# A change to a kernel

A Trainium2 kernel in raw Bass. Each change is traced through the code before it is run; then its result is given, and at the end why.

## The inputs

From the reference program:

~~~python
D_MODEL = 1024
BATCH = 1
SEQ = 128
DEPTH = 2
DEC_BATCH = 1
DEC_SEQ = 512
PAST_LEN = 128
GRID_W = 64
N_MIXERS = 2
N_DA = (DEPTH + 1) // 2
N_ML = DEPTH // 2
DA_HEADS = 8
DA_DK = 64
DA_DV = 2 * DA_DK
DA_QK = DA_HEADS * 2 * DA_DK
DA_V = DA_HEADS * DA_DV
ML_HEADS = 4
ML_DK = D_MODEL // 2 // ML_HEADS
ML_DV = D_MODEL // ML_HEADS
ML_QK = ML_HEADS * ML_DK
ML_V = ML_HEADS * ML_DV
ML_GATES = 2 * 2 * ML_HEADS
ML_IN = 2 * ML_QK + 2 * ML_V + ML_GATES
ML_CHUNK = 64
CONV_W = 3
D_FF = 2816
Q_BLOCK = 128
ROPE_THETA = 10000.0
ALPHA = (2 * DEPTH) ** 0.25
BETA = (8 * DEPTH) ** -0.25
EPS = 1e-5
kernel_name = 'hybrid_diffattn_mlstm_dit_step'
~~~

The reference program's inputs, by name, type and shape:

~~~text
x_prompt: float32 [1, 128, 1024]
x_sample: float32 [1, 512, 1024]
c: float32 [1, 1024]
cache_k: float32 [1, 1, 128, 8, 2, 64]
cache_v: float32 [1, 1, 128, 8, 128]
state_C: float32 [1, 1, 2, 4, 128, 256]
state_n: float32 [1, 1, 2, 4, 128]
state_m: float32 [1, 1, 2, 4]
c_ctx: float32 [1024]
ada_w: float32 [2, 1024, 6144]
ada_b: float32 [2, 6144]
ln_g: float32 [2, 2, 1024]
ln_b: float32 [2, 2, 1024]
da_w_qkv: float32 [1, 1024, 3072]
da_lam: float32 [1, 4, 64]
da_subln: float32 [1, 128]
da_w_o: float32 [1, 1024, 1024]
ml_w_in: float32 [1, 1024, 3088]
ml_conv_w: float32 [1, 3, 1024]
ml_conv_b: float32 [1, 1024]
ml_b_gate: float32 [1, 16]
ml_norm_w: float32 [1, 4, 256]
ml_w_out: float32 [1, 1024, 1024]
ffn_w_up: float32 [2, 1024, 5632]
ffn_conv_w: float32 [2, 3, 5632]
ffn_conv_b: float32 [2, 5632]
ffn_w_down: float32 [2, 2816, 1024]
~~~

## The kernel

This version passes the check below. Parts that the changes do not touch are left out, as marked.

~~~python
import math
from contextlib import ExitStack
import numpy as np
import concourse.bass as bass
from concourse import mybir
F32 = mybir.dt.float32
F32R = mybir.dt.float32r
ALU = mybir.AluOpType
ACT = mybir.ActivationFunctionType
AX = mybir.AxisListType
P = 128
D = 1024
KT = D // P
CTX, LAT = 128, 512
PAST = 128
C0, L0 = 0, CTX
TP = CTX + LAT
HALF = TP // 2
DFF = 2816
GH = DFF // P // 2
WMAX = GH * P
DA_HEADS, DK = 8, 64
ML_HEADS, MDK, MDV = 4, 128, 256
# ... lines 24 to 27 left out
LAM_INIT = 0.8 - 0.6 * math.exp(-0.3 * 0)
QSCALE = DK ** -0.5
# ... lines 30 to 35 stand in the diff
RUN = 7
PAD = 30
# ... lines 38 to 52 left out
U_QKV = 0
U_WO = U_QKV + 3 * DA_HEADS
# ... lines 55 to 69 left out
PART = {1: ((HALF, TP, 1),), 0: ((C0, L0, 0), (L0, HALF, 1))}
PIECES = ((0, 0, L0, 0, 0), (0, L0, HALF, L0, 1), (1, 0, HALF, HALF, 1))
SPANS = ((C0, C0 + CTX, 0), (L0, L0 + LAT, 1))
def _turn_uses():
    order = []
# ... lines 75 to 87 stand in the diff
def _ml_uses():
    order = [("a", 0), ("a", 1), ("g", 0)]
    for h in range(ML_HEADS):
        if h:
            order += [("a", 2 * h + 1), ("t", 5 * h - 1)]
        order += [("k", h), ("t", 5 * h)]
# ... lines 94 to 105 left out
    if what in "qk":
# ... lines 107 to 112 left out
def hybrid_step(nc, a, o):
    ctx = ExitStack()
    with ctx:
        def sb(name, shape, dt=F32, scope=ctx):
            return scope.enter_context(nc.sbuf_tensor(name, shape, dt))
        def ps(name, shape, scope=ctx):
            return scope.enter_context(nc.psum_tensor(name, shape, F32))
        def sem(name):
            return ctx.enter_context(nc.semaphore(name))
# ... lines 122 to 137 left out
        nst = sb("nst", [P, 2, ML_HEADS])
        mst = sb("mst", [P, 1])
# ... lines 140 to 148 stand in the diff
            fus = [sb(f"fus{k}", [P, TP], F32, s) for k in range(2)]
            fcv = [sb(f"fcv{k}", [P, TP], F32, s) for k in range(2)]
# ... lines 151 to 153 left out
            with ExitStack() as g:
                wnh = [sb(f"wnh{k}", [P, D], F32R, g) for k in range(2)]
# ... lines 156 to 176 stand in the diff
            Ah = sb("Ah", [P, 5, LAT], F32R, s)
            Al = sb("Al", [P, 5, LAT], F32R, s)
# ... lines 179 to 184 stand in the diff
            lamp = sb("lamp", [P, 2, DK], F32, s)
        with ExitStack() as s:
# ... lines 187 to 215 left out
            with ExitStack() as g:
# ... lines 217 to 219 left out
            hO = sb("hO", [P, 2, TP], F32, s)
            sig = sb("sig", [P, 2, TP], F32, s)
# ... lines 222 to 227 stand in the diff
            st_va = ps("st_va", [P, 2, 512], s)
        with ExitStack() as s:
            pspare = ps("pspare", [P, 2, 512], s)
            pmod = [ps(f"pmod{k}", [P, 4, 2 * RUN], s) for k in range(2)][::-1]
            prow = [ps(f"prow{k}", [P, 512], s) for k in range(2)]
        with ExitStack() as s:
            pspare2 = ps("pspare2", [P, 2, 512], s)
            pfrow = ps("pfrow", [P, 512], s)
# ... lines 236 to 244 left out
        vec_in, const_in, rope_in, ckv_in, swapped = (
            sem(n) for n in ("vec_in", "const_in", "rope_in", "ckv_in", "swapped"))
        w_landed = [sem(f"w_landed{k}") for k in range(2)]
        w_hi, w_lo = sem("w_hi"), sem("w_lo")
        mlast_done = sem("mlast_done")
        part_used, part_hi, part_lo = sem("part_used"), sem("part_hi"), sem("part_lo")
        tile_done = sem("tile_done")
        pj_copied = sem("pj_copied")
        pj_added = sem("pj_added")
        aw_landed = [sem(f"aw_landed{k}") for k in range(AS)]
        xin = [sem(f"xin{j}") for j in range(KT)]
# ... lines 256 to 261 stand in the diff
        row_copied, row_turned = sem("row_copied"), sem("row_turned")
        cond_ready, cond_padded, ones_ready = sem("cond_ready"), sem("cond_padded"), sem("ones_ready")
        h32_ready, h_hi, h_ready = sem("h32_ready"), sem("h_hi"), sem("h_ready")
        o_ready, x_ready = sem("o_ready"), sem("x_ready")
        mu_done, musq_ready, sq_ready, ss_ready, va_done, var_ready, rstd_ready, rstd_psum, xn_ready = (
            sem(n) for n in ("mu_done", "musq_ready", "sq_ready", "ss_ready", "va_done", "var_ready", "rstd_ready",
                             "rstd_psum", "xn_ready"))
        half_done, half_added, sx_half, ss_half, hh_hi, hh_lo = (
            sem(n) for n in ("half_done", "half_added", "sx_half", "ss_half", "hh_hi", "hh_lo"))
        conv_ready, silu_ready, prod_ready, g_hi, g_ready = (
            sem(n) for n in ("conv_ready", "silu_ready", "prod_ready", "g_hi", "g_ready"))
        out_done, y_ready = sem("out_done"), sem("y_ready")
        lam_prod, lam_exp = sem("lam_prod"), sem("lam_exp")
        sc_done, nmax_ready, exp_ready, att_ready = (sem(n) for n in ("sc_done", "nmax_ready", "exp_ready", "att_ready"))
        t_full, t_free = sem("t_full"), sem("t_free")
        at_hi = sem("at_hi")
        roped, qk_hi, qk_ready, v_hi = (sem(n) for n in ("roped", "qk_hi", "qk_ready", "v_hi"))
        kv_out = [sem("k_out"), sem("v_out")]
        ck_split, sc_part = sem("ck_split"), sem("sc_part")
        ckc_hi = sem("ckc_hi")
        o_full, o_free, osq_ready, onorm, rms_ready = (
            sem(n) for n in ("o_full", "o_free", "osq_ready", "onorm", "rms_ready"))
        (wg_in, wg_clear, tri_in, wgh_ready, wg_ready, g_done, g_copied, ax_ready, ln_ready, lf_ready, a_ready, gm_ready, gx_ready,
         gq_ready, ab_ready, mt_full, mt_free, ms_done, ma_ready, mk_ready, me_ready, mat_hi, mo_full, mo_free,
         msq_ready, mrstd, mconv, msilu, mq_hi, ml_split, mc_hi, c0_in, c0_split, mv_full, mv_hi, mv_lo, c_out, mout_done, sig_ready) = (
            sem(n) for n in (
# ... lines 288 to 291 left out
        block = ctx.enter_context(nc.Block())
# ... lines 293 to 298 left out
        def _(sp):
            sp.dma_start(vec[:, :], a["vecs"]).then_inc(vec_in, 16)
            sp.dma_start(ident[:, :], a["mats"][:, 0]).then_inc(const_in, 16)
            def load(src, pair, k, width, first=False):
                if not first:
                    sp.wait_ge(w_lo, 2 * pair + k - 1)
                sp.dma_start(wraw[k][:, 0:width], src).then_inc(w_landed[k], 16)
            def load_ada(units):
                for u in units:
                    if u >= AS:
                        sp.wait_ge(aw_used, u - AS + 1)
                    sp.dma_start(awr[u % AS][:, :, :].rearrange("p a n -> p (a n)"), a["w_ada"][u]).then_inc(aw_landed[u % AS], 16)
            def load_block(n, first=False):
                for k in range(FS):
                    if not first:
                        sp.wait_ge(fw_used, 4 * n + k - 3)
# ... lines 315 to 321 stand in the diff
                loop(sp, n // 2, body)
            def load_pair(w, base, i, width, at):
# ... lines 324 to 330 stand in the diff
                for b in range(P // half):
                    c = b ^ 1
                    sp.dma_start(sx[half * b:half * (b + 1), 0:LAT], h32t[half * c:half * (c + 1), w, L0:L0 + LAT]).then_inc(swapped, 16)
            load_ada(range(11))
            load_qkv(0)
            load_qkv(1)
            load_ada(range(11, 16))
            for j in range(KT):
# ... lines 339 to 357 stand in the diff
                    b = base + half * (2 * GH + KT)
                    at = (2 * layer + half) * 2 * GH
                    if layer:
                        load_run(a["w_up"], b, 2 * GH, D, at=at)
                    else:
                        for i in range(3):
                            load_pair(a["w_up"], b, i, D, at)
                        if half == 0:
                            sp.wait_ge(tile_done, b + 2)
# ... lines 367 to 374 left out
            sp.dma_start(wgf[:, :, :], a["w_gate"]).then_inc(wg_in, 16)
            sp.dma_start(trm[:, :, :], a["mats"][:, 4:6]).then_inc(tri_in, 16)
# ... lines 377 to 380 left out
            sp.dma_start(o["state_n"], nst[:, :, :].rearrange("p d h -> p (d h)")).then_inc(out_done, 16)
            for d in range(2):
                sp.dma_start(o["state_m"][4 * d:4 * d + 4].rearrange("(a c) -> a c", c=1), mst[32 * d:32 * d + 4, :]).then_inc(out_done, 16)
            for i, c in enumerate(HALVES):
                for n, j in enumerate(ORDER if i else range(KT)):
                    sp.wait_ge(y_ready, KT * i + n + 1)
                    sp.dma_start(o["yT"][:, j, cols_of(c)], X[:, j, cols_of(c)]).then_inc(out_done, 16)
# ... lines 388 to 392 left out
        def _(pool):
# ... lines 394 to 508 left out
        def _(pe):
            mm = nc.tensor.matmul
# ... lines 511 to 535 left out
            def first_pair(pair, ready, base, inst, js=FULL, reads=((), ())):
                for j in js:
                    pe.wait_ge(h_hi, KT * inst + j + 1)
                    for k in range(2):
                        tile(pair, k, [j], pairs=2, read=reads[k], terms=(0, 1))
# ... lines 541 to 548 stand in the diff
                        g = 32 * ((2 * kp + r) % 4)
                        last = mm(out[g:g + 32, :], conds[:, 2 * kp + r, PAD - 2 * b:PAD - 2 * b + 32], bufs[u % len(bufs)][:, r, :],
                                  start=(b == 0 and kp < 2), stop=(b == n - 1 and kp >= 2))
# ... lines 552 to 566 stand in the diff
                    last = mm(pfmod[:, q, :], frow[:, q * P:(q + 1) * P], pick[:, :], start=True, stop=True)
                last.then_inc(frow_turned, 1)
            def mean_stats(n, i):
# ... lines 570 to 573 left out
                mm(st_mu[:, c, 0:HALF], mean_w[:, :], sx[:, cols_of(c)], start=True, stop=True).then_inc(mu_done, 1)
            def square_stats(n, i):
                c = HALVES[i]
                pe.wait_ge(ss_half, 2 * n + i + 1)
                mm(st_va[:, c, 0:HALF], mean_w[:, :], ss[:, cols_of(c)], start=True, stop=True).then_inc(va_done, 1)
# ... lines 579 to 608 left out
            def ffn(layer, base, n):
                for half in range(2):
# ... lines 611 to 620 left out
                        up(1)
                    if layer:
# ... lines 623 to 630 stand in the diff
                        up(9)
                        ffn_turn(half)
# ... lines 633 to 649 left out
            pe.wait_ge(cond_padded, 1)
# ... lines 651 to 653 left out
            def qkv(v, ks):
                tile(v // 2, v % 2, ks)
            def scores(h, st):
# ... lines 657 to 661 left out
                if i == 4:
                    pe.wait_ge(qk_ready, 2 * h + 2)
# ... lines 664 to 677 left out
                last.then_inc(sc_done, 1)
            def t_wait(use):
                if use > 0:
                    pe.wait_ge(t_free, use)
            def turn(h, st):
                idx = 5 * h + st
                pe.wait_ge(att_ready, idx + 1)
                t_wait(USE["t", idx])
                for c in range(1 if st == 0 else 5):
                    last = nc.tensor.transpose(psT[:, :, :].rearrange("p a b -> p (a b)")[:, c * P:(c + 1) * P],
                                               pr[idx % 2][:, 0, c * P:(c + 1) * P], ident[:, :])
# ... lines 689 to 695 stand in the diff
                    last = mm(psO[:, 0:CTX], v_[par][:, 5, :], t_[:, :], start=(n == 0), stop=(n == 2))
                last.then_inc(o_full, 1)
            def values_lat(h):
                par = h % 2
                pe.wait_ge(t_free, USE["t", 5 * h + 4] + 1)
                pe.wait_ge(o_free, 2 * h + 1)
                for c in range(5):
                    for n, (v_, t_) in enumerate(((Vh, Ah), (Vh, Al), (Vl, Ah))):
                        last = mm(psO[:, :], v_[par][:, c, :], t_[:, c, :], start=(c == 0 and n == 0),
                                  stop=(c == 4 and n == 2))
                last.then_inc(o_full, 1)
            def rms(h):
                pe.wait_ge(osq_ready, h + 1)
                t_wait(USE["r", h])
                for c in range(2):
# ... lines 711 to 717 stand in the diff
                    last = nc.tensor.transpose(psT[:, :, :].rearrange("p a b -> p (a b)")[:, c * P:(c + 1) * P],
# ... lines 719 to 794 stand in the diff
                for j in ks:
                    pe.wait_ge(h_hi, KT + j + 1)
                    tile(U_WO // 2, k, [j], pairs=2, read=(pj_added, 2), terms=(0, 1))
                    pe.wait_ge(o_ready, j + 1)
                    tile(U_WO // 2, k, [j], pairs=2, terms=(2,))
# ... lines 800 to 920 left out
            def m_head(h):
                prev, last = h > 0, h + 1 == ML_HEADS
# ... lines 923 to 1024 left out
        def _(act):
# ... lines 1026 to 1031 left out
            def evac(pair, k, dst, pairs=1):
                act.wait_ge(tile_done, 2 * pair + k + 1)
                nc.scalar.copy(dst.rearrange("p (a b) -> p a b", a=2), pj[k if pairs == 2 else 0][:, :, 0:HALF]
                               ).then_inc(pj_copied, 1)
# ... lines 1036 to 1156 left out
            def build(j):
# ... lines 1158 to 1163 left out
                nc.scalar.copy(Hh[:, j, :], h32[j % 2][:, :]).then_inc(h_hi, 1)
# ... lines 1165 to 1169 left out
            def load_cache(h):
                if h > 0:
                    act.wait_ge(ck_split, h)
                act.dma_start(ckv[:, 0, :], a["cache_kT"][h]).then_inc(ckv_in, 16)
                act.dma_start(ckv[:, 1, :], a["cache_v"][h]).then_inc(ckv_in, 16)
            def exps(h, st):
                idx = 5 * h + st
                act.wait_ge(nmax_ready, idx + 1)
                w = CTX if st == 0 else LAT + PAST
                for m in range(2):
                    last = fn(pr[idx % 2][:, m, 0:w], psS[:, 640 * m:640 * m + w], ACT.Exp, bias=sm[:, 2 + m:3 + m],
                              scale=QSCALE, accum_out=sm[:, 4 + m:5 + m])
                last.then_inc(exp_ready, 1)
            def turned(h, st):
                act.wait_ge(t_full, USE["t", 5 * h + st] + 1)
                if st == 0:
                    nc.scalar.copy(Aph[:, :], psT[:, 0, 0:CTX]).then_inc(at_hi, 1)
                else:
                    i = QT[st]
                    nc.scalar.copy(Ah[:, :, i * P:(i + 1) * P], psT[:, :, :].rearrange("p a b -> p (a b)")[:, 0:5 * P].rearrange(
                        "p (c q) -> p c q", c=5)).then_inc(at_hi, 1)
            def unit_split(v, guard=True):
                split(v // 2, v % 2, guard=guard)
# ... lines 1193 to 1205 stand in the diff
                act.dma_start(o_[n], dst[:, C0:C0 + CTX]).then_inc(kv_out[which], 16)
            def q_hi(n):
                act.wait_ge(roped, 2 * n + 1)
                nc.scalar.copy(Qh[n % 2][:, :], h32[0][:, :]).then_inc(qk_hi, 1)
            def cache_hi(n):
                act.wait_ge(ckv_in, 32 * (n + 1))
                nc.scalar.copy(Kh[n % 2][:, L0 + LAT:KW], ckv[:, 0, :])
                nc.scalar.copy(Vh[n % 2][:, 4, :], ckv[:, 1, :]).then_inc(ckc_hi, 1)
            def k_hi(n):
                act.wait_ge(roped, 2 * n + 2)
                nc.scalar.copy(Kh[n % 2][:, 0:L0 + LAT], h32[1][:, 0:L0 + LAT]).then_inc(qk_hi, 1)
            def values_hi(h):
                act.wait_ge(t_full, USE["v", h] + 1)
                t = psT[:, :, :].rearrange("p a b -> p (a b)")[:, 0:5 * P].rearrange("p (c q) -> p c q", c=5)
                nc.scalar.copy(Vh[h % 2][:, 0:4, :], t[:, 0:4, :])
                nc.scalar.copy(Vh[h % 2][:, 5, :], t[:, 4, :]).then_inc(v_hi, 1)
            def output_hi(src, done, tiles, per=1):
                for j in tiles:
                    act.wait_ge(done, j // per + 1)
                    nc.scalar.copy(Hh[:, j, :], src[:, j, :]).then_inc(h_hi, 1)
            def o_out(h, span, w):
                act.wait_ge(o_full, 2 * h + w + 1)
                nc.scalar.copy(O32[:, h, span[0]:span[1]], psO[:, 0:span[1] - span[0]]).then_inc(o_free, 1)
            def o_square(h):
                act.drain()
                fn(ss[:, :], O32[:, h, :], ACT.Square).then_inc(osq_ready, 1)
            def rms(h):
                act.wait_ge(t_full, USE["r", h] + 1)
                fn(rs[:, :, :], psT[:, :, 0:HALF], ACT.Ln, scale=1.0 / P, bias=EPS).then_inc(t_free, 1)
# ... lines 1235 to 1284 stand in the diff
            load_cache(0)
            copy_q(0)
            copy_kv(0, 0, h32[1])
            unit_split(2)
# ... lines 1289 to 1299 stand in the diff
            o_square(DA_HEADS - 1)
            rms(DA_HEADS - 1)
            part_split(U_WO, 0)
            output_hi(O32, onorm, (KT - 1,))
            acc_tiles(U_WO, 0, D, parted=True)
# ... lines 1305 to 1400 left out
            def m_head(h):
                prev, last = h > 0, h + 1 == ML_HEADS
# ... lines 1403 to 1508 left out
        def _(dve):
# ... lines 1510 to 1512 left out
            def add_bias(pm, t0, n):
                pm4 = pm[:, :, 0:2 * n].rearrange("p q (b m) -> p b q m", m=2)
                m4 = mods[:, t0:t0 + 4 * n, :].rearrange("p (b q) m -> p b q m", q=4)
                b4 = vec[:, V_ADAB + t0:V_ADAB + t0 + 4 * n].rearrange("p (b q) -> p b q", q=4)
# ... lines 1517 to 1528 stand in the diff
            def pad_cond(t):
                nc.vector.memset(t[:, :, :], 0.0)
                dve.drain()
                dve.wait_ge(cond_ready, 1)
                nc.vector.tensor_copy(t[:, :, PAD:PAD + 2], cond[:, :, :]).then_inc(cond_padded, 1)
            def build_lo(j):
                dve.wait_ge(h_hi, j + 1)
                tt(Hl[:, j, :], h32[j % 2][:, :], Hh[:, j, :].bitcast(F32), ALU.subtract).then_inc(h_ready, 1)
# ... lines 1537 to 1677 left out
            def ffn(layer, base):
                for half in range(2):
# ... lines 1680 to 1684 left out
                    def body(i):
                        for k in range(2):
                            f, c = fus[k], fcv[k]
                            dve.wait_ge(pj_copied, copied + 2 * i + k + 1)
# ... lines 1689 to 1695 left out
                        gh, gl = (g[:, bass.ds(i, 1), :].rearrange("p a t -> p (a t)") for g in (Gh, Gl))
                        tt(gl, fpr[:, :], gh.bitcast(F32), ALU.subtract).then_inc(g_ready, 1)
# ... lines 1698 to 1705 stand in the diff
                            body(i)
                        dve.wait_ge(frow_turned, half + 1)
                        add_bias(pfmod, 4 * (NB + RUN * half), RUN)
# ... lines 1709 to 1714 left out
                            coefficients((1, 1))
                    gated(b + 2 * GH, layer * NMOD + 5 * KT, half == 1)
# ... lines 1717 to 1723 stand in the diff
                tt(pick[:, :], pick[:, :], ident[:, g:g + 2 * RUN], ALU.add)
            copy_rows(0)
            dve.wait_ge(row_turned, 1)
            add_bias(pmod[0], 0, 4)
# ... lines 1728 to 1740 left out
            def nmax(h, st):
                dve.wait_ge(sc_done, 5 * h + st + 1)
                w = CTX if st == 0 else LAT + PAST
                s_ = psS[:, 0:2 * (LAT + PAST)].rearrange("p (m k) -> p m k", m=2)[:, :, 0:w]
                nc.vector.tensor_reduce(sm[:, 0:2], s_, AX.X, ALU.max)
                dve.drain()
                ts(sm[:, 2:4], sm[:, 0:2], -QSCALE, None, ALU.mult).then_inc(nmax_ready, 1)
            def combine(h, st):
# ... lines 1749 to 1759 left out
            def turned(h, st):
                dve.wait_ge(at_hi, 5 * h + st + 1)
                if st == 0:
                    tt(Apl[:, :], psT[:, 0, 0:CTX], Aph[:, :].bitcast(F32), ALU.subtract).then_inc(t_free, 1)
                else:
                    i = QT[st]
                    t = psT[:, :, :].rearrange("p a b -> p (a b)")[:, 0:5 * P].rearrange("p (c q) -> p c q", c=5)
                    tt(Al[:, :, i * P:(i + 1) * P], t, Ah[:, :, i * P:(i + 1) * P].bitcast(F32), ALU.subtract).then_inc(t_free, 1)
            def rotate(which, n):
# ... lines 1769 to 1774 left out
                tt(x, x, sx[:, 0:LAT], ALU.add).then_inc(roped, 1)
                dve.drain()
            def q_lo(n):
                dve.wait_ge(qk_hi, 2 * n + 1)
                tt(Ql[n % 2][:, :], h32[0][:, :], Qh[n % 2][:, :].bitcast(F32), ALU.subtract).then_inc(qk_ready, 1)
            def k_lo(n):
                par = n % 2
                dve.wait_ge(ckc_hi, n + 1)
                tt(Kl[par][:, L0 + LAT:KW], ckv[:, 0, :], Kh[par][:, L0 + LAT:KW].bitcast(F32), ALU.subtract)
                tt(Vl[par][:, 4, :], ckv[:, 1, :], Vh[par][:, 4, :].bitcast(F32), ALU.subtract).then_inc(ck_split, 1)
                dve.wait_ge(qk_hi, 2 * n + 2)
                tt(Kl[par][:, 0:L0 + LAT], h32[1][:, 0:L0 + LAT], Kh[par][:, 0:L0 + LAT].bitcast(F32),
                   ALU.subtract).then_inc(qk_ready, 1)
            def values_lo(n):
                par = n % 2
                dve.wait_ge(v_hi, n + 1)
                t = psT[:, :, :].rearrange("p a b -> p (a b)")[:, 0:5 * P].rearrange("p (c q) -> p c q", c=5)
                tt(Vl[par][:, 0:4, :], t[:, 0:4, :], Vh[par][:, 0:4, :].bitcast(F32), ALU.subtract)
                tt(Vl[par][:, 5, :], t[:, 4, :], Vh[par][:, 5, :].bitcast(F32), ALU.subtract).then_inc(t_free, 1)
            def normalise(h):
                dve.wait_ge(rms_ready, h + 1)
# ... lines 1796 to 1830 stand in the diff
            rotate("k", 0)
# ... lines 1832 to 1840 stand in the diff
            normalise(DA_HEADS - 1)
            coefficients((0, 0), mod(0, 3), mod(0, 4))
            dve.wait_ge(x_scaled, KT)
            gated(U_WO, 2 * KT, True)
            for w in range(2):
                dve.wait_ge(kv_out[w], 16 * DA_HEADS)
# ... lines 1847 to 2032 left out
            def m_head(h):
                prev, last = h > 0, h + 1 == ML_HEADS
# ... lines 2035 to 2109 left out
def _layout(x):
# ... lines 2111 to 2115 left out
    order = [[t for j in range(h * GH, (h + 1) * GH) for t in (j, 2 * GH + j)] for h in range(2)]
    pick = lambda v, h: cols(v)[:, order[h]]
# ... lines 2118 to 2163 left out
~~~

## The check

Each version is built for the chip and then run in the instruction-level simulator with its race detector on. The run must end, and the outputs must be finite and agree with the reference within bounds. A version can fail by a data race, a semaphore race, a deadlock, NaN or inf, wrong values, a read of memory that it has not written, or a refusal by the build. The simulator fills memory that was never written with NaN and refuses most reads of bytes that still belong to an earlier tile.

## Change 1, to the kernel above

~~~diff
--- before.py
+++ after.py
@@ -30,6 +30,7 @@
 KSCALE = MDK ** -0.5
 NMOD = 6 * KT
 NB = 10
+NP = 6
 NF = DEPTH * NMOD // 4 - NB
 AS = 11
 FS = 4
@@ -75,13 +76,24 @@
     for h in range(DA_HEADS):
         if h:
             order.append(("t", 5 * h - 1))
-        order += [("v", h), ("t", 5 * h), ("t", 5 * h + 1), ("t", 5 * h + 2), ("t", 5 * h + 3)]
+        if h == DA_HEADS - 1:
+            order.append(("v", h))
+        order += [("t", 5 * h), ("t", 5 * h + 1), ("t", 5 * h + 2), ("t", 5 * h + 3)]
+        if h < DA_HEADS - 1:
+            order.append(("v", h))
         if h:
             order.append(("r", h - 1))
     order += [("t", 5 * DA_HEADS - 1), ("r", DA_HEADS - 1)]
     return {u: n for n, u in enumerate(order)}
 USE = _turn_uses()
 QT = (4, 0, 1, 2, 3)
+def _qkv_unit(what, h):
+    if what == "q":
+        return 3 * h - 1 if h else 0
+    if what == "k":
+        return 3 * h if h else 1
+    return min(3 * h + 4, 3 * DA_HEADS - 1)
+QKV_ORDER = [at for _, at in sorted((_qkv_unit(what, h), 3 * h + c) for h in range(DA_HEADS) for c, what in enumerate("qkv"))]
 GROWS = 100
 GR = 36
 G_MAX, G_E0, G_MIN, G_WS = 0, 5, 10, 15
@@ -140,9 +152,12 @@
         sx = sb("sx", [P, TP])
         ss = sb("ss", [P, TP])
         rs = sb("rs", [P, 2, HALF])
+        with ExitStack() as g:
+            lwh = sb("lwh", [P, 2, 512], F32, g)
         h32t = sb("h32t", [P, 2, TP])
         h32 = [h32t[:, k, :] for k in range(2)]
         pick = sb("pick", [P, 2 * RUN])
+        condp = sb("condp", [P, KT, PAD + 32])
         with ExitStack() as s:
             Gh = sb("Gh", [P, GH, TP], F32R, s)
             Gl = sb("Gl", [P, GH, TP], F32R, s)
@@ -156,21 +171,21 @@
                 wnl = [sb(f"wnl{k}", [P, D], F32R, g) for k in range(2)]
             fwr = [sb(f"fwr{k}", [P, 2, 512], F32, s) for k in range(FS)]
             frow = sb("frow", [P, 512], F32, s)
-            condf = sb("condf", [P, KT, PAD + 32], F32, s)
         with ExitStack() as s:
             awr = [sb(f"awr{k}", [P, 2, 512], F32, s) for k in range(5)]
             behind = sb("behind", [P, 9448], F32, s)
             awr += [sb(f"awr{k}", [P, 2, 512], F32, s) for k in range(5, AS)]
             arow = sb("arow", [P, 512], F32, s)
-            conda = sb("conda", [P, KT, PAD + 32], F32, s)
         with ExitStack() as s:
             O32 = sb("O32", [P, KT, TP], F32, s)
             v32 = sb("v32", [P, TP], F32, s)
-            Qh = [sb(f"Qh{k}", [P, TP], F32R, s) for k in range(2)]
-            Ql = [sb(f"Ql{k}", [P, TP], F32R, s) for k in range(2)]
             KW = TP + PAST
-            Kh = [sb(f"Kh{k}", [P, KW], F32R, s) for k in range(2)]
-            Kl = [sb(f"Kl{k}", [P, KW], F32R, s) for k in range(2)]
+            with ExitStack() as g:
+                lwq = sb("lwq", [P, 2, 512], F32, g)
+            Qh, Ql = map(list, zip(*[(sb(f"Qh{k}", [P, TP], F32R, s), sb(f"Ql{k}", [P, TP], F32R, s)) for k in range(2)]))
+            with ExitStack() as g:
+                lwk = sb("lwk", [P, 2, 512], F32, g)
+            Kh, Kl = map(list, zip(*[(sb(f"Kh{k}", [P, KW], F32R, s), sb(f"Kl{k}", [P, KW], F32R, s)) for k in range(2)]))
             Vh = [sb(f"Vh{k}", [P, 6, P], F32R, s) for k in range(2)]
             Vl = [sb(f"Vl{k}", [P, 6, P], F32R, s) for k in range(2)]
             pr = [sb(f"pr{k}", [P, 2, LAT + PAST], F32, s) for k in range(2)]
@@ -179,6 +194,7 @@
             Aph = sb("Aph", [P, CTX], F32R, s)
             Apl = sb("Apl", [P, CTX], F32R, s)
             rope = sb("rope", [P, 2, LAT], F32, s)
+            lwr = [rope, lwq, lwk, lwh]
             ckv = sb("ckv", [P, 2, P], F32, s)
             sm = sb("sm", [P, 16], F32, s)
             lam = sb("lam", [P, 8], F32, s)
@@ -222,6 +238,8 @@
             hOt = [hO[:, k, :] for k in range(2)]
             gr = [O32m[0:GR, k, :] for k in range(6)]
         pj = [ps(f"pj{k}", [P, 2, 512]) for k in range(1)]
+        lrow = pj[0][:, 0, :]
+        lmod = pj[0][:, 1, 0:32].rearrange("p (q w) -> p q w", q=4)
         with ExitStack() as s:
             pj.append(ps("pj1", [P, 2, 512], s))
             st_mu = ps("st_mu", [P, 2, 512], s)
@@ -256,6 +274,9 @@
         fw_landed = [sem(f"fw_landed{k}") for k in range(FS)]
         fw_used, frow_copied, frow_turned = sem("fw_used"), sem("frow_copied"), sem("frow_turned")
         mods_ready = sem("mods_ready")
+        lw_landed = [sem(f"lw_landed{k}") for k in range(4)]
+        lw_used, lrow_copied, lrow_turned, lmods_ready = (
+            sem(n) for n in ("lw_used", "lrow_copied", "lrow_turned", "lmods_ready"))
         mur_ready, side_ready = sem("mur_ready"), sem("side_ready")
         coef_ready, x_scaled = sem("coef_ready"), sem("x_scaled")
         aw_used = sem("aw_used")
@@ -315,7 +336,19 @@
                     sp.dma_start(fwr[k][:, :, :].rearrange("p a n -> p (a n)"), a["w_ada"][bass.ds(4 * NB + 4 * n + k, 1)].rearrange(
                         "a p n -> p (a n)")).then_inc(fw_landed[k], 16)
             def load_qkv(v):
-                load(a["w_qkv"][v], v // 2, v % 2, D, first=v < 2)
+                load(a["w_qkv"][QKV_ORDER[v]], v // 2, v % 2, D, first=v < 2)
+            def load_last():
+                for u in range(4 * (NB - NP)):
+                    if u == 0:
+                        sp.wait_ge(roped, 2 * DA_HEADS)
+                    elif u < 3:
+                        sp.wait_ge(sc_done, 5 * (DA_HEADS - 1))
+                    elif u == 3:
+                        sp.wait_ge(qk_ready, 2 * DA_HEADS)
+                        sp.wait_ge(kv_out[0], 16 * DA_HEADS)
+                    else:
+                        sp.wait_ge(lw_used, u - 3)
+                    sp.dma_start(lwr[u % 4][:, :, :].rearrange("p a n -> p (a n)"), a["w_ada"][4 * NP + u]).then_inc(lw_landed[u % 4], 16)
             def load_run(w, base, n, width, at=0):
                 def body(i):
                     load_pair(w, base, i, width, at)
@@ -324,7 +357,7 @@
                 for k in range(2):
                     load(w[bass.ds(2 * i + k + at, 1)].rearrange("a p n -> p (a n)"), base // 2 + i, k, width)
             def swap(n, w):
-                sp.wait_ge(pj_copied, 3 * n + w + 1)
+                sp.wait_ge(pj_copied, _qkv_unit("qk"[w], n) + 1)
                 if 2 * n + w > 0:
                     sp.wait_ge(roped, 2 * n + w)
                 half = DK // 4
@@ -339,19 +372,23 @@
                 sp.dma_start(X[:, j, :], a["xT"][:, j]).then_inc(xin[j], 16)
             load_qkv(2)
             load_qkv(3)
-            load_ada(range(16, 27))
+            load_ada(range(16, 4 * NP))
             sp.dma_start(rope[:, :, :], a["rope"]).then_inc(rope_in, 16)
             swap(0, 0)
-            load_ada(range(27, 35))
             swap(0, 1)
-            load_ada(range(35, 39))
             load_qkv(4)
-            load_ada(range(39, 4 * NB))
             load_qkv(5)
+            swap(1, 0)
             for v in range(6, U_WO + 2):
-                load(a["w_qkv"][v] if v < U_WO else a["w_wo"][v - U_WO], v // 2, v % 2, D)
-                if v % 3 < 2:
-                    swap(v // 3 - 1, v % 3)
+                if v < U_WO:
+                    load_qkv(v)
+                else:
+                    load(a["w_wo"][v - U_WO], v // 2, v % 2, D)
+                if v % 3 == 0:
+                    swap(v // 3 - 1, 1)
+                elif v % 3 == 2 and v < U_WO:
+                    swap(v // 3, 0)
+            load_last()
             load_run(a["w_wo"], U_WO + 2, KT - 2, D, at=2)
             def load_ffn(layer, base):
                 for half in range(2):
@@ -541,8 +578,8 @@
                     pe.wait_ge(ready, base + j + 1)
                     for k in range(2):
                         tile(pair, k, [j], pairs=2, terms=(2,))
-            def block(b, n, out, conds, bufs, landed, used, at):
-                for kp in range(4):
+            def block(b, n, out, conds, bufs, landed, used, at, kps=range(4)):
+                for kp in kps:
                     u = at + kp
                     pe.wait_ge(landed[u % len(bufs)], 16 * (u // len(bufs) + 1))
                     for r in range(2):
@@ -552,15 +589,25 @@
                     last.then_inc(used, 1)
             def ada_block(n):
                 k = 0 if n < 4 else 1
-                block(n - 4 * k, 6 if k else 4, prow[k], conda, awr, aw_landed, aw_used, 4 * n)
+                block(n - 4 * k, NP - 4 if k else 4, prow[k], condp, awr, aw_landed, aw_used, 4 * n)
+            def last_blocks(pieces):
+                for p in pieces:
+                    if p == 0:
+                        pe.wait_ge(pj_copied, 3 * DA_HEADS)
+                    block(p // 2, NB - NP, lrow, condp, lwr, lw_landed, lw_used, 4 * (p // 2), range(2 * (p % 2), 2 * (p % 2) + 2))
+            def last_turn():
+                pe.wait_ge(lrow_copied, 1)
+                for q in range(4):
+                    last = mm(lmod[:, q, :], v32[:, L0 + q * P:L0 + (q + 1) * P], pick[:, 0:8], start=True, stop=True)
+                last.then_inc(lrow_turned, 1)
             def ada_turn(k):
                 pe.wait_ge(row_copied, k + 1)
-                w = 12 if k else 8
+                w = 2 * (NP - 4) if k else 8
                 for q in range(4):
                     last = mm(pmod[k][:, q, 0:w], arow[:, q * P:(q + 1) * P], pick[:, 0:w], start=True, stop=True)
                 last.then_inc(row_turned, 1)
             def ffn_block(n):
-                block(n % RUN, RUN, pfrow, condf, fwr, fw_landed, fw_used, 4 * n)
+                block(n % RUN, RUN, pfrow, condp, fwr, fw_landed, fw_used, 4 * n)
             def ffn_turn(half):
                 pe.wait_ge(frow_copied, half + 1)
                 for q in range(4):
@@ -623,8 +670,6 @@
                         with pe.Fori(2, GH) as i:
                             up(i)
                     else:
-                        if half == 0:
-                            pe.wait_ge(cond_padded, 2)
                         for i in range(2, 2 + RUN):
                             up(i)
                             ffn_block(RUN * half + i - 2)
@@ -689,7 +734,7 @@
                 last.then_inc(t_full, 1)
             def values_ctx(h):
                 par = h % 2
-                pe.wait_ge(t_free, USE["t", 5 * h] + 1)
+                pe.wait_ge(t_free, max(USE["t", 5 * h], USE["v", h]) + 1)
                 if h > 0:
                     pe.wait_ge(o_free, 2 * h)
                 for n, (v_, t_) in enumerate(((Vh, Aph), (Vh, Apl), (Vl, Aph))):
@@ -711,7 +756,7 @@
                     last = mm(psT[:, c, 0:HALF], ones[:, :], ss[:, c * HALF:(c + 1) * HALF], start=True, stop=True)
                 last.then_inc(t_full, 1)
             def turn_v(h):
-                pe.wait_ge(pj_copied, 3 * h + 3)
+                pe.wait_ge(pj_copied, _qkv_unit("v", h) + 1)
                 t_wait(USE["v", h])
                 for c in range(5):
                     col = L0 + c * P if c < 4 else C0
@@ -719,76 +764,77 @@
                                                v32[:, col:col + P], ident[:, :])
                 last.then_inc(t_full, 1)
             def head(h):
-                nxt, nxt2, prev, last = h + 1 < DA_HEADS, h + 2 < DA_HEADS, h > 0, h + 1 == DA_HEADS
-                q, k, v, q2 = (3 * h + 3 + c for c in range(4))
+                prev = h > 0
+                q, k, v, q2 = (3 * h + 2 + c for c in range(4))
+                scores(h, 0)
+                qkv(q, [7])
+                if prev:
+                    turn(h - 1, 4)
+                qkv(k, [0, 1])
+                if prev:
+                    values_lat(h - 1)
+                scores(h, 1)
+                qkv(k, [2, 3, 4])
+                turn(h, 0)
+                qkv(k, [5, 6])
+                scores(h, 2)
+                qkv(k, [7])
+                turn(h, 1)
+                qkv(v, [0, 1, 2, 3])
+                scores(h, 3)
+                qkv(v, [4])
+                turn(h, 2)
+                qkv(v, [5, 6, 7])
+                scores(h, 4)
+                qkv(q2, [0])
+                turn(h, 3)
+                qkv(q2, [1, 2, 3])
+                turn_v(h)
+                qkv(q2, [4, 5])
+                if prev:
+                    rms(h - 1)
+                qkv(q2, [6])
+                values_ctx(h)
+            def last_head(h):
                 def wo(ks):
                     for j in ks:
                         pe.wait_ge(o_ready, j + 1)
                         done = tile(U_WO // 2, 0, [j], pairs=2)
                     return done
                 scores(h, 0)
-                if nxt:
-                    qkv(q, [7])
-                if prev:
-                    turn(h - 1, 4)
-                if nxt:
-                    qkv(k, [0, 1])
-                if prev:
-                    values_lat(h - 1)
+                qkv(3 * DA_HEADS - 1, [7])
+                turn(h - 1, 4)
+                last_blocks([0, 1])
+                values_lat(h - 1)
                 scores(h, 1)
                 turn_v(h)
-                if nxt:
-                    qkv(k, [2, 3, 4])
+                last_blocks([2, 3])
                 turn(h, 0)
-                if nxt:
-                    qkv(k, [5, 6])
-                if last:
-                    wo([0, 1])
+                last_blocks([4])
                 scores(h, 2)
-                if nxt:
-                    qkv(k, [7])
+                last_blocks([5])
                 turn(h, 1)
                 values_ctx(h)
-                if nxt:
-                    qkv(v, [0, 1, 2, 3])
-                if last:
-                    wo([2, 3])
+                last_blocks([6, 7])
                 scores(h, 3)
-                if nxt:
-                    qkv(v, [4])
                 turn(h, 2)
-                if nxt:
-                    qkv(v, [5, 6, 7])
-                if last:
-                    wo([4])
+                last_turn()
                 scores(h, 4)
-                if nxt2:
-                    qkv(q2, [0])
+                pe.wait_ge(lmods_ready, 1)
+                wo([0])
                 turn(h, 3)
-                if last:
-                    wo([5]).then_inc(part_used, 1)
-                if nxt2:
-                    qkv(q2, [1, 2, 3])
-                if prev:
-                    rms(h - 1)
-                if nxt2:
-                    qkv(q2, [4, 5, 6])
+                wo([1, 2, 3])
+                rms(h - 1)
+                wo([4, 5]).then_inc(part_used, 1)
             first_pair(0, h_ready, 0, 0)
             ada_block(4)
+            qkv(2, [0, 1])
             ada_block(5)
-            qkv(2, [0, 1, 2, 3])
-            ada_block(6)
-            qkv(2, [4, 5, 6, 7])
-            qkv(3, [0, 1])
-            ada_block(7)
-            qkv(3, [2, 3])
-            ada_block(8)
-            qkv(3, [4, 5])
-            ada_block(9)
-            qkv(3, [6])
+            qkv(2, [2, 3, 4, 5, 6])
             ada_turn(1)
-            for h in range(DA_HEADS):
+            for h in range(DA_HEADS - 1):
                 head(h)
+            last_head(DA_HEADS - 1)
             def out_unit(k, ks):
                 if k:
                     pe.wait_ge(exp_ready, 5 * DA_HEADS)
@@ -1193,13 +1239,14 @@
             def copy_q(n):
                 if n > 0:
                     act.wait_ge(qk_ready, 2 * n - 1)
-                evac(3 * n // 2, 3 * n % 2, h32[0][:, :])
+                v = _qkv_unit("q", n)
+                evac(v // 2, v % 2, h32[0][:, :])
             def copy_kv(n, which, dst):
                 if n > 0:
                     act.wait_ge(kv_out[which], 16 * n)
                     if which == 0:
                         act.wait_ge(qk_ready, 2 * n)
-                v = 3 * n + 1 + which
+                v = _qkv_unit("kv"[which], n)
                 evac(v // 2, v % 2, dst[:, :], pairs=2 if v == 1 else 1)
                 act.drain()
                 o_ = o["cache_kT"] if which == 0 else o["cache_vT"]
@@ -1235,50 +1282,58 @@
                 act.drain()
                 fn(rs[:, :, :], rs[:, :, :], ACT.Exp, scale=-0.5).then_inc(rms_ready, 1)
             def head(h):
-                nxt, prev, last = h + 1 < DA_HEADS, h > 0, h + 1 == DA_HEADS
-                k, v, q2, k2 = (3 * h + 4 + c for c in range(4))
-                if nxt:
-                    copy_q(h + 1)
+                prev = h > 0
+                copy_q(h + 1)
                 if prev:
                     turned(h - 1, 4)
                 exps(h, 0)
-                if nxt:
-                    unit_split(v)
-                else:
-                    act.wait_ge(tile_done, 3 * DA_HEADS)
-                    output_hi(O32, onorm, (0, 1))
+                unit_split(3 * h + 4)
                 if prev:
                     o_out(h - 1, (L0, L0 + LAT), 1)
-                values_hi(h)
                 exps(h, 1)
                 turned(h, 0)
                 if prev:
                     o_square(h - 1)
-                if nxt:
-                    load_cache(h + 1)
-                    copy_kv(h + 1, 0, h32[1])
-                else:
-                    output_hi(O32, onorm, (2, 3))
+                load_cache(h + 1)
+                copy_kv(h + 1, 0, h32[1])
+                turned(h, 1)
+                exps(h, 2)
+                q_hi(h + 1)
+                unit_split(3 * h + 5)
+                turned(h, 2)
+                exps(h, 3)
+                cache_hi(h + 1)
+                copy_kv(h, 1, v32)
+                k_hi(h + 1)
+                turned(h, 3)
+                exps(h, 4)
+                values_hi(h)
+                unit_split(3 * h + 6)
+                if prev:
+                    rms(h - 1)
+                o_out(h, (C0, C0 + CTX), 0)
+            def last_head(h):
+                copy_kv(h, 1, v32)
+                turned(h - 1, 4)
+                exps(h, 0)
+                unit_split(U_WO + 1)
+                o_out(h - 1, (L0, L0 + LAT), 1)
+                values_hi(h)
+                exps(h, 1)
+                turned(h, 0)
+                o_square(h - 1)
+                act.wait_ge(tile_done, 3 * DA_HEADS)
+                output_hi(O32, onorm, (0, 1))
                 turned(h, 1)
                 exps(h, 2)
                 o_out(h, (C0, C0 + CTX), 0)
-                if nxt:
-                    q_hi(h + 1)
-                    unit_split(q2)
-                else:
-                    output_hi(O32, onorm, (4, 5))
+                output_hi(O32, onorm, (2, 3))
                 turned(h, 2)
                 exps(h, 3)
-                if nxt:
-                    cache_hi(h + 1)
-                    copy_kv(h + 1, 1, v32)
-                    k_hi(h + 1)
+                output_hi(O32, onorm, (4, 5))
                 turned(h, 3)
                 exps(h, 4)
-                if nxt:
-                    unit_split(k2)
-                if prev:
-                    rms(h - 1)
+                rms(h - 1)
             nc.scalar.preload_act_table_set("natural_log_exp_and_others")
             act.wait_ge(lam_prod, 1)
             fn(lam[:, 2:4], lam[:, 0:2], ACT.Exp).then_inc(lam_exp, 1)
@@ -1289,11 +1344,10 @@
             unit_split(3)
             q_hi(0)
             cache_hi(0)
-            copy_kv(0, 1, v32)
             k_hi(0)
-            unit_split(4)
-            for h in range(DA_HEADS):
+            for h in range(DA_HEADS - 1):
                 head(h)
+            last_head(DA_HEADS - 1)
             turned(DA_HEADS - 1, 4)
             output_hi(O32, onorm, (DA_HEADS - 2,))
             o_out(DA_HEADS - 1, (L0, L0 + LAT), 1)
@@ -1517,12 +1571,17 @@
                 last = tt(m4, pm4, b4[:, :, :, None].to_broadcast([P, n, 4, 2]), ALU.add)
                 if t0 == 16:
                     last.then_inc(mods_ready, 1)
+                if t0 == 4 * NP:
+                    last.then_inc(lmods_ready, 1)
                 dve.drain()
             def copy_rows(k):
-                dve.wait_ge(aw_used, 4 * NB if k else 16)
+                dve.wait_ge(aw_used, 4 * NP if k else 16)
                 if k:
                     dve.wait_ge(row_turned, 1)
                 nc.vector.tensor_copy(arow[:, :], prow[k][:, :]).then_inc(row_copied, 1)
+            def copy_last():
+                dve.wait_ge(lw_used, 4 * (NB - NP))
+                nc.vector.tensor_copy(v32[:, L0:L0 + LAT], lrow).then_inc(lrow_copied, 1)
             def copy_block(half):
                 dve.wait_ge(fw_used, 4 * RUN * (half + 1))
                 nc.vector.tensor_copy(frow[:, :], pfrow[:, :]).then_inc(frow_copied, 1)
@@ -1698,8 +1757,6 @@
                     if layer:
                         loop(dve, GH, body)
                     else:
-                        if half == 0:
-                            pad_cond(condf)
                         loop(dve, 9, body)
                         copy_block(half)
                         with dve.Fori(9, GH) as i:
@@ -1717,7 +1774,7 @@
             nc.vector.memset(xa[:, :], 0.0).then_inc(pj_added, 1)
             nc.vector.memset(xb[:, :], 0.0).then_inc(pj_added, 1)
             dve.wait_ge(const_in, 16)
-            pad_cond(conda)
+            pad_cond(condp)
             tt(pick[:, :], ident[:, 0:2 * RUN], ident[:, 32:32 + 2 * RUN], ALU.add)
             for g in (64, 96):
                 dve.drain()
@@ -1796,35 +1853,51 @@
                 stt(out=O32[:, h, :], in0=O32[:, h, :], scalar=lam[:, 6:7], in1=rs[:, :, :].rearrange("p a b -> p (a b)"),
                     op0=ALU.mult, op1=ALU.mult).then_inc(onorm, 1)
             def head(h):
-                nxt, prev = h + 1 < DA_HEADS, h > 0
-                if prev:
+                if h > 0:
                     combine(h - 1, 4)
                 nmax(h, 0)
                 if h > 1:
                     normalise(h - 2)
-                if prev:
+                if h > 0:
                     turned(h - 1, 4)
                 combine(h, 0)
                 nmax(h, 1)
-                values_lo(h)
                 turned(h, 0)
-                if nxt:
-                    rotate("q", h + 1)
+                rotate("q", h + 1)
                 combine(h, 1)
                 nmax(h, 2)
                 turned(h, 1)
                 combine(h, 2)
                 nmax(h, 3)
                 turned(h, 2)
-                if nxt:
-                    rotate("k", h + 1)
+                rotate("k", h + 1)
                 combine(h, 3)
                 nmax(h, 4)
-                if nxt:
-                    q_lo(h + 1)
+                q_lo(h + 1)
                 turned(h, 3)
-                if nxt:
-                    k_lo(h + 1)
+                k_lo(h + 1)
+                values_lo(h)
+            def last_head(h):
+                combine(h - 1, 4)
+                nmax(h, 0)
+                normalise(h - 2)
+                turned(h - 1, 4)
+                combine(h, 0)
+                nmax(h, 1)
+                values_lo(h)
+                turned(h, 0)
+                combine(h, 1)
+                nmax(h, 2)
+                turned(h, 1)
+                combine(h, 2)
+                nmax(h, 3)
+                copy_last()
+                turned(h, 2)
+                combine(h, 3)
+                nmax(h, 4)
+                dve.wait_ge(lrow_turned, 1)
+                add_bias(lmod, 4 * NP, NB - NP)
+                turned(h, 3)
             dve.wait_ge(rope_in, 16)
             rotate("q", 0)
             q_lo(0)
@@ -1832,9 +1905,10 @@
             k_lo(0)
             copy_rows(1)
             dve.wait_ge(row_turned, 2)
-            add_bias(pmod[1], 2 * KT, 6)
-            for h in range(DA_HEADS):
+            add_bias(pmod[1], 2 * KT, NP - 4)
+            for h in range(DA_HEADS - 1):
                 head(h)
+            last_head(DA_HEADS - 1)
             combine(DA_HEADS - 1, 4)
             normalise(DA_HEADS - 2)
             turned(DA_HEADS - 1, 4)
~~~

### Trace

1. Diff, in order.
 - NP=6. `_turn_uses` moves ("v",h) after the fourth "t", except in head 7. `_qkv_unit` and QKV_ORDER reorder the weight units.
 - SBUF: lwh over h32t; condp resident, replacing conda and condf; lwq over Qh[0]/Ql[0]; lwk over Kh[0]/Kl[0]; lwr = [rope, lwq, lwk, lwh].
 - PSUM: lrow and lmod are the two banks of pj[0]. New semaphores: lw_landed[4], lw_used, lrow_copied, lrow_turned, lmods_ready.
 - SP: load_qkv, load_last, swap and the load loop. PE: block(kps), last_blocks, last_turn, values_ctx, turn_v, head, last_head.
 - ACT: copy_q, copy_kv, head, last_head. DVE: add_bias, copy_rows, copy_last, head, last_head; pad_cond runs once.

2. Unit numbers. q: 0,2,5,…,20. k: 1,3,6,…,21. v: 4,7,…,22, then min(25,23)=23. This is a permutation of 0..23. ACT evacuates q0, k0; head 0 copies units 2,3,4; head 6 copies 20,21,22; last_head copies 23. So pj_copied rises in unit order, and swap's `_qkv_unit(...)+1` and turn_v's count are exact. PE head(h) uses 3h+2..3h+5: head 0 takes 2(k 7),3,4,5; head 6 takes 20..23, with 23's slice [7] in last_head.

3. Splits. Units 2,3 come first, then 3h+4, 3h+5, 3h+6: head 0 gives 4,5,6, head 6 gives 22,23,24, last_head gives 25. The sequence is unbroken. The Pool code and the body of split are left out; their unit order sees no change.

4. Can SP stall the heads? load(v) waits w_lo v-1, the split of v-2. For h=1: load(8) needs split 6, at the end of ACT head 0; swap(2,0) then needs pj_copied 6, which is copy_q(2), first in head 1. load(9) needs split 7, after exps(1,0); swap(2,1) needs copy_kv(2,0), before rotate("k",2). For h=6: load(23), swap(7,0), load(24) needing split 22, swap(7,1), load(25) needing split 23. Each need lies earlier than its consumer, so no cycle appears. At the start, load(4) and load(5) need splits 2 and 3, both before head 0.

5. Turn counts. PE head order is t(h-1,4), t(h,0..3), v(h), r(h-1); last_head is t(6,4), v(7), t(7,0..3), r(6). Both equal `_turn_uses`. DVE frees in the same order: turned 0..3, then values_lo(h); ACT rms frees r. In head h, values_ctx waits `max(USE["t", 5*h], USE["v", h]) + 1`, so V's low half is written. Aph is next overwritten after turn(h+1,0), which PE issues after values_ctx(h); the skill's PSUM page states matmuls start and complete in program order. Closed.

6. v32 in the middle heads: evac of v(h) waits tile_done 3h+5, and that tile follows turn_v(h-1) on PE; `kv_out[which], 16 * n` covers the store. Vh[h%2] was last read by values_lat(h-2), in head h-1. cache_hi(h+1) follows exps(h,3), hence PE's values_lat(h-1).

7. Middle-head waits. ACT copy_kv(h+1,0) needs tile 3h+3's last slice, after scores(h,2) on PE; scores(h,2) needs nothing printed from beyond that point on ACT. q2's first slice needs v copied; ACT does that after exps(h,3) and turned(h,2), both fed earlier by PE. k_lo(h+1) follows turned(h,3), whose at_hi comes after k_hi on ACT. values_hi(h) follows exps(h,4), while PE's turn_v is later than scores(h,4). No engine waits on its own future.

8. Overlays. lwq is 1024 words within Qh[0]+Ql[0]=1280; lwk 1024 within 1536. Index 0 serves even heads, last head 6; the wait `sc_done, 5 * (DA_HEADS - 1)`=35 is scores(6,4). lwh covers 1024 of h32t's 1280; qk_ready 16 ends q_lo/k_lo of head 7 (each after its ACT high copy), kv_out[0] 128 ends the K stores, and the swap reads ended before rotate. rope waits roped 16, the last rotate; rotate's inner lines are left out, but the increment is on its final add. Does anything rewrite h32 before lwh is read? Printed code up to the end of last_head has none.

9. load_last ring: u=4 waits lw_used 1 (slot 0 consumed), u=9 waits 6, u=15 waits 12. PE waits landed 16·(u//4+1): 16, 48 (u=9), 64. One DMA per semaphore is in flight. Pieces 0..7 map to b=p//2, kp pairs 0–1 then 2–3, u=0..15, index 24..39. Starts occur at b=0, kp 0 and 1, in quadrants 0,32 and 64,96; later matmuls accumulate. Column window 30−2b, b≤3, lies inside 62.

10. Are pj[0]'s banks free? Piece 0 waits pj_copied 24, all units evacuated. copy_last waits lw_used 16, copies 512 columns into v32[128:640]; turn_v(7) precedes pieces 2.. on PE, and the V store reads only columns 0:128. last_turn waits lrow_copied, writes the other bank with 8 columns per q; lmod is [P,4,8], so add_bias with n=4 fits, tiles 24..39. wo([0]) waits lmods_ready, attached to DVE's read. No bank meets two engines.

11. last_head cycle check. DVE does nmax(7,3) after scores(7,3), with pieces 6,7 already issued; then copy_last, turned(7,2), combine, nmax(7,4), then lrow_turned, which PE gives before scores(7,4). PE wo([0]) waits lmods_ready before turn(7,3), and DVE's turned(7,3) follows add_bias. o_ready 1..6 needs onorm ≤6: normalise(5) is in this DVE head, and ACT output_hi up to (4,5) precedes exps(7,4). rms(6) needs o_square(6), earlier on ACT. It runs through.

12. Ada head part: 24 units, blocks 4,5 with n=2, `w = 2 * (NP - 4)`=4, tiles 16..23, copy_rows waits 24. Tiles 24..39 come before `coefficients((0, 0), mod(0, 3), mod(0, 4))` on the same DVE, with a drain in add_bias. The mods_ready consumer is left out; gate tiles 16..23 are ready there.

13. condp is zeroed and filled once, PE waits cond_padded 1, and nothing printed rewrites it, so ffn_block may read it. Space: resident growth is 496 words (1984 bytes), with the same removed from two scopes; the full total cannot be formed. The awr/behind scope starts with 5 slots = O32's 5120 words, and v32..Vl is 9344 ≤ 9448, unchanged by pairing Qh with Ql.

14. Forecast: no fault found. The riskiest access is the ring in live attention memory, above all lwh over h32t; `qk_ready, 2 * DA_HEADS` with `kv_out[0], 16 * DA_HEADS` closes it. Remaining doubt lies in left-out Pool code and the mods_ready reader. A pass is expected.

Verdict before the run: it passes the check (chance of passing: 80 in 100).

### Result

The version passed the check. It also gave the right result on a Trainium2 chip.

## Why change 1 passed

A near version deadlocked:

~~~text
DeadlockException: Deadlock detected!
simulate(): machine quiescent with 14 timeline(s) still parked — deadlock:
  Core 0: DVE waits for SP, SP waits for DVE.
  The program has branches, so an instruction said to be still to come may never run.
  Core 0: DVE is stuck at I-14083 (TensorTensor, kernel.py:1828): swapped (Sem104) is 1792 and must be >= 1920. SP I-289 (DMACopy, kernel.py:366) would add 16, but SP is stuck at it; 7 more instructions would add to it.
[cut]
~~~

From that version to this one:

~~~diff
--- before.py
+++ after.py
@@ -387,5 +387,5 @@
                 if v % 3 == 0:
                     swap(v // 3 - 1, 1)
-                elif v % 3 == 2 and v < U_WO - 1:
+                elif v % 3 == 2 and v < U_WO:
                     swap(v // 3, 0)
             load_last()
~~~

The change leaves the swaps for the rotation in two places: `swap(0, 0)`, `swap(0, 1)` and `swap(1, 0)` before the loop, the other thirteen inside it. The easiest break is a lost one at the end of that loop. `swap(v // 3, 0)` at v = 8, 11, …, 23 gives heads 2 to 7 their q swap, and `swap(v // 3 - 1, 1)` at v = 6, 9, …, 24 gives heads 1 to 7 their k swap. `elif v % 3 == 2 and v < U_WO:` with U_WO = 24 lets v = 23 through, so `swap(7, 0)` is issued.

The near version's `v < U_WO - 1` excludes exactly v = 23. Each swap issues 8 DMAs of 16 (P // half = 128 // 16), so 128. Fourteen earlier swaps make 1792, the value in the message; the fifteenth would make 1920, which DVE awaits. SP has gone on to `swap(7, 1)`, whose `sp.wait_ge(roped, 2 * n + w)` asks for 15, while the stuck rotation leaves roped at 14. That fits "SP I-289" plus "7 more instructions": the 8 DMAs of that swap. DVE waits for SP and SP for DVE.

The rule, that every awaited increment must be issued before its issuer waits for something that the waiter does only after that wait, comes from the code and the message. The passing version also gave the right result on the chip.

The trace in hindsight. The forecast was right. Step 4 decided it: it lists "load(23), swap(7,0), load(24) needing split 22, swap(7,1)", the very swap that the near version drops, though it does not total the swapped count (16 swaps of 128, 2048). Step 2's unit numbers, step 9's ring waits (1, 6, 12 and 16, 48, 64) and step 13's 496 and 9344 words recount correctly.

Steps 3, 8, 12 and 13 leaned on left-out lines: the split body and Pool code, the inner lines of rotate, the reader of mods_ready, the space total. The pass settles those doubts for the simulator, and the chip's right result agrees.

To carry over. When a change reorders loads and moves paired DMAs into a loop with conditions, list which loop index issues each one, through the last head, and check the total against the semaphore value the consumer awaits.
